# A change to a kernel

A Trainium2 kernel in raw Bass. Each change is traced through the code before it is run; then its result is given, and at the end why.

## The inputs

From the reference program:

~~~python
D_MODEL = 2048
BATCH = 1
SEQ = 1024
DEPTH = 1
DEC_BATCH = 8
DEC_SEQ = 4
PAST_LEN = 8192
PAGE_SIZE = 128
ML_H = 4
ML_W = D_MODEL // 2
ML_DH = ML_W // ML_H
SA_H = 4
SA_W = D_MODEL // 4
SA_DH = SA_W // SA_H
MEM_H = 4
MEM_W = D_MODEL // 4
MEM_DH = MEM_W // MEM_H
MIX_W = ML_W + SA_W + MEM_W
IDX_H = 8
IDX_D = 64
IDX_SCALE = (IDX_H * IDX_D) ** -0.5
TOPK_MAX = 256
N_MEM = 256
CHUNK = 64
Q_BLOCK = 128
ROPE_THETA = 10000.0
EPS = 1e-6
F32 = jnp.float32
IN_SPLITS = (
    ('ml_q', ML_W), ('ml_k', ML_W), ('ml_v', ML_W), ('ml_o', ML_W), ('ml_z', ML_W),
    ('ml_i', ML_H), ('ml_f', ML_H),
    ('sa_q', SA_W), ('sa_k', SA_W), ('sa_v', SA_W), ('sa_z', SA_W),
    ('idx_q', IDX_H * IDX_D), ('idx_k', IDX_D), ('idx_w', IDX_H),
    ('mem_q', MEM_W), ('mem_z', MEM_W),
)
IN_W = sum(w for _, w in IN_SPLITS)
kernel_name = 'hymba_mlstm_dsa_memory_decode_step'
_drawn_inputs = setup_inputs
def setup_inputs(seed: int = 0) -> dict:
    key = jax.random.key(seed)
    ks = jax.random.split(key, 24)
    n_pages = PAST_LEN // PAGE_SIZE
    n_used = DEC_BATCH * n_pages
    n_pool = n_used + (n_used + 3) // 4
    def nrm(k, shape, s=1.0):
        return s * jax.random.normal(k, shape, F32)
    page_table = jax.random.permutation(ks[10], n_pool)[:n_used].reshape(DEC_BATCH, n_pages).astype(jnp.int32)
    b_gates = jnp.concatenate([nrm(ks[14], (DEPTH, ML_H), 0.1), 3.0 + nrm(ks[15], (DEPTH, ML_H), 0.5)], axis=-1)
    return {
        'x_prompt': nrm(ks[0], (BATCH, SEQ, D_MODEL)),
        'x_sample': nrm(ks[1], (DEC_BATCH, DEC_SEQ, D_MODEL)),
        'state_mlstm_C': nrm(ks[2], (DEPTH, DEC_BATCH, ML_H, ML_DH, ML_DH), 0.05),
        'state_mlstm_n': nrm(ks[3], (DEPTH, DEC_BATCH, ML_H, ML_DH), 0.5),
        'state_mlstm_m': nrm(ks[4], (DEPTH, DEC_BATCH, ML_H)),
        'cache_k': nrm(ks[5], (DEPTH, n_pool, PAGE_SIZE, SA_H, SA_DH)),
        'cache_v': nrm(ks[6], (DEPTH, n_pool, PAGE_SIZE, SA_H, SA_DH)),
        'cache_kidx': nrm(ks[7], (DEPTH, n_pool, PAGE_SIZE, IDX_D)),
        'cache_mem_k': nrm(ks[8], (DEPTH, DEC_BATCH, N_MEM, MEM_H, MEM_DH)),
        'cache_mem_v': nrm(ks[9], (DEPTH, DEC_BATCH, N_MEM, MEM_H, MEM_DH)),
        'page_table': page_table,
        'mem_prompt': nrm(ks[11], (BATCH, N_MEM, D_MODEL)),
        'g_pre': 1.0 + nrm(ks[12], (DEPTH, D_MODEL), 0.05),
        'w_in': nrm(ks[13], (DEPTH, D_MODEL, IN_W), D_MODEL ** -0.5),
        'b_gates': b_gates,
        'g_head': 1.0 + nrm(ks[16], (DEPTH, ML_W), 0.05),
        'w_mem_k': nrm(ks[17], (DEPTH, D_MODEL, MEM_W), D_MODEL ** -0.5),
        'w_mem_v': nrm(ks[18], (DEPTH, D_MODEL, MEM_W), D_MODEL ** -0.5),
        'g_mem': 1.0 + nrm(ks[19], (DEPTH, D_MODEL), 0.05),
        'w_out': nrm(ks[20], (DEPTH, MIX_W, D_MODEL), MIX_W ** -0.5),
        'g_post': 1.0 + nrm(ks[21], (DEPTH, D_MODEL), 0.05),
    }
def setup_inputs(seed=0):
    import zlib
    import numpy as np
    out = dict(_drawn_inputs(seed))
    spreads = {}
    factors = {}
    for name, (base, spread) in spreads.items():
        noise = np.random.default_rng([zlib.crc32(name.encode()), seed]).standard_normal(out[name].shape)
        drawn = base * np.exp(spread * noise) if base else spread * noise
        out[name] = jnp.asarray(drawn.astype(out[name].dtype))
    for name, factor in factors.items():
        out[name] = (out[name] * factor).astype(out[name].dtype)
    return out
~~~

## The kernel

This version passes the check below. Parts that the changes do not touch are left out, as marked.

~~~python
import math
from contextlib import ExitStack
import numpy as np
import concourse.bass as bass
from concourse import mybir
F32 = mybir.dt.float32
I32 = mybir.dt.int32
U32 = mybir.dt.uint32
BF16 = mybir.dt.bfloat16
ALU = mybir.AluOpType
ACT = mybir.ActivationFunctionType
AX = mybir.AxisListType.X
P = 128
D = 2048
KT = D // P
SEQ = 1024
DEC_B, DEC_T = 8, 4
NS = DEC_B * DEC_T
TOK = SEQ + NS
QT = SEQ // P
ML_H, ML_D = 4, 256
ML_W = ML_H * ML_D
CHUNK = P
NCH = SEQ // CHUNK
H, DH = 4, 128
# ... lines 26 to 43 left out
T_Q, T_K, T_MQ, T_IQ, T_IK, T_SLOTS = 0, 4, 8, 12, 16, 17
# ... lines 45 to 69 left out
class Program:
    def __init__(self, nc, ins, outs):
        self.nc, self.ins, self.outs = nc, ins, outs
# ... lines 73 to 78 left out
    def queue_sems(self, name, n):
        return [self.outer.enter_context(self.nc.semaphore(f"{name}{j}")) for j in range(n)]
# ... lines 81 to 93 left out
    def sems(self, name, n):
        return [self.sem(f"{name}{j}") for j in range(n)]
    def sb(self, name, shape, dt=F32, at=None):
        return (at or self.outer).enter_context(self.nc.sbuf_tensor(name, shape, dt))
    def ps(self, name, shape, at, dt=F32):
# ... lines 99 to 116 left out
        S = k.sem
        T = lambda name, shape: k.sb("gate_" + name, shape, F32, at=st)
        self.k = k
        self.loaded, self.steps, self.acted, self.ready, self.order, self.stored = (
            S("gates_loaded"), S("gate_steps"), S("gate_act"), S("gate_rows_ready"), S("gate_order"), S("gates_stored"))
# ... lines 122 to 124 left out
        k, ins, g_in = self.k, self.k.ins, self.loaded
# ... lines 126 to 161 left out
        order = Order(dve, self.order)
# ... lines 163 to 221 left out
        at = 0
# ... lines 223 to 250 left out
def project_index(k):
    nc, ins, outs = k.nc, k.ins, k.outs
    S = k.sem
# ... lines 254 to 265 left out
    (k.pti_in,), (k.wcol_in,), k.pages = k.queue_sems("pti_loaded", 1), k.queue_sems("wcol_loaded", 1), k.queue_sems("pages_loaded", 2)
    ROWS = QT + 3
    with ExitStack() as st:
# ... lines 269 to 273 left out
        area = k.area
# ... lines 275 to 287 left out
        gain = area[:, 4 * D:5 * D]
# ... lines 289 to 293 left out
        at = 7 * TOK
# ... lines 295 to 326 left out
        def _(sp):
# ... lines 328 to 379 left out
            sp.dma_start(gain, ins["g_pre"][0:1, :].partition_broadcast(P)).then_inc(gains, 16)
# ... lines 381 to 385 left out
            for n in range(2, ROWS):
                load_x(n)
                if n == 5:
                    sp.dma_start(gain_mem, ins["g_mem"][0:1, :].partition_broadcast(P)).then_inc(gmem_in, 16)
# ... lines 390 to 489 left out
        def _(act):
# ... lines 491 to 514 left out
            def keep_group(n, g):
# ... lines 516 to 527 left out
                act.dma_start(k.headT[:, T_IQ:T_IK, at_], keep_at[:, 0:4, 0:r]).then_inc(r_stored, 16)
                act.dma_start(k.headT[0:IDX_D, T_IK, at_], keep_at[0:IDX_D, 4, 0:r]).then_inc(r_stored, 16)
# ... lines 530 to 644 left out
def select(k):
    nc, ins, outs = k.nc, k.ins, k.outs
    S = k.sem
# ... lines 648 to 653 left out
    ki_in, q_in, q_free = S("kiT_loaded"), k.sems("qiT_loaded", 2), S("qiT_free")
    dots, relus, accs, biased = S("dots_ready"), S("relu_ready"), S("score_summed"), S("score_biased")
    order_sem = S("select_dve_order")
    causal_ready, sel_ready, (sel_out,) = S("causal_ready"), S("selection_ready"), k.queue_sems("selection_stored", 1)
    (causal_out,) = k.queue_sems("causal_stored", 1)
    counted, bias_set, limits_set, search_sem = k.sems("span_counted", 2), k.sems("search_bias_set", 2), S("limits_set"), S("search_order")
    cand_ready, starts_ready, list_ready, gc_ready = (
        S("cand_ready"), S("list_starts_ready"), S("merged_list_ready"), S("rid_clamped"))
    cand_out, vals_in, lists_in, list_out, list_in = k.queue_sems("selected_dma", 5)
    k_in, k_free, qb_in = k.queue_sems("k_gathered", 4), S("k_free"), k.queue_sems("qb_loaded", 2)
    dots_s, wz_ready, table_in = S("key_dots_ready"), S("wz_ready"), S("page_table_loaded")
    q_loaded, product, decoded = k.sems("quarter_loaded", 5), S("product_ready"), S("quad_decode_ready")
    first_read, sums_read, decode_read = S("first_products_read"), S("sums_read"), S("quad_decode_copied")
    w_sums, x_sums, shaped = S("weight_sums"), S("row_sums"), S("quad_shaped")
    quad_out, decode_out = k.sems("quad_stored", 4), S("quad_decode_stored")
# ... lines 669 to 676 stand in the diff
    def place_in_group(n):
        return (n % 8) // 2 + 4 * (n % 2)
# ... lines 679 to 681 left out
    k.mk = flat[:, 0:2 * HW].rearrange("p (c n) -> p c n", c=2)
    k.mkd = flat[:, 2 * HW:12 * HW].rearrange("p (u c n) -> p u c n", u=5, c=2)
# ... lines 684 to 689 stand in the diff
        pout = k.sb("pout_b", [P, 6, 512], at=st)
        pout_dec = k.sb("pout_dec", [P, P], at=st)
# ... lines 692 to 694 left out
        f1, f2 = flat[:, 14336:16384], k.area[:, 8192:10240]
        ki = [flat[:, 8192:16384], k.area[:, 0:8192]]
# ... lines 697 to 703 left out
        causal = spare[:, :].rearrange("p (t n) -> p t n", t=2)
# ... lines 705 to 776 left out
        def _(sp):
# ... lines 778 to 783 left out
            sp.dma_start(ktn[0:64, :], k.headT[0:IDX_D, T_IK, SEQ:TOK]).then_inc(const, 16)
            for s2 in range(2):
                sp.dma_start(kiT[64 * s2:64 * s2 + 64, :], k.headT[0:IDX_D, T_IK, 0:SEQ]).then_inc(ki_in, 16)
            for name, dst in (("new_bias", nbias), ("qrel", qrel), ("slot0", slot0), ("cand_base", cbase)):
                sp.dma_start(dst[:], ins[name][:, :]).then_inc(small, 16)
            sp.dma_start(kpos[:], ins["kpos"][0:1, :].partition_broadcast(P)).then_inc(small, 16)
            sp.dma_start(new0[:], ins["new_ids"][0:1, 0:2 * NS].partition_broadcast(P)).then_inc(small, 16)
            sp.dma_start(iw[:, :, :], k.proj[2 * P:SEQ, C_IW:C_MQ].rearrange("(i p) h -> p i h", p=P)
                         ).then_inc(small, 16)
            for tile, u in ((2, 0), (3, 1)):
                sp.dma_start(qiT[:, u, :, :], k.headT[:, T_IQ:T_IK, tile * P:(tile + 1) * P]).then_inc(q_in[u], 16)
# ... lines 795 to 857 left out
            def quad(n):
# ... lines 859 to 866 left out
                if n + 1 == NQ:
                    sp.dma_start(k.mk, outs["prompt_mem_k"].rearrange("(c p) n -> p c n", p=P)).then_inc(k.mk_in, 16)
# ... lines 869 to 873 left out
                if n + 1 == NQ:
                    for b in range(2):
                        sp.dma_start(k.mvd[:, 2 * b:2 * b + 2, :], ins["cache_mem_v"][b].rearrange("(c p) n -> p c n", p=P)
                                     ).then_inc(k.mvd_in, 16)
# ... lines 878 to 884 left out
                    store_quad(n, 2, t)
                sp.wait_ge(product, 28 * n + 24)
# ... lines 887 to 892 stand in the diff
                for t in range(4):
                    store_quad(n, 3, t)
                if n + 1 == NQ:
                    sp.wait_ge(product, 28 * n + 28)
                    sp.dma_start(k.v, outs["prompt_v"].rearrange("(c p) n -> p c n", p=P)).then_inc(k.keys_in, 16)
            for n in range(NQ):
                quad(n)
                if fq.column(n) == C_SV + 0:
                    stored_by(n + 1)
                    sp.dma_start(outs["prompt_v"][:, :], k.proj[0:SEQ, C_SV:C_SV + HW]).then_inc(v_out, 16)
                    sp.dma_start(outs["sample_v"][:, :], k.proj[SEQ:TOK, C_SV:C_SV + HW]).then_inc(v_out, 16)
                if n == IDS_IN - 2:
                    sp.wait_ge(sel_out, 16 * 10)
                    sp.dma_start(ptb.rearrange("p b j -> p (b j)"),
                                 ins["page_table"].rearrange("(o b) j -> o (b j)", o=1).partition_broadcast(P)
# ... lines 908 to 912 left out
                if n == ROTARY_IN + 3:
                    sp.wait_ge(kq_stored, 16 * (N_TILES + 1))
                    sp.wait_ge(v_out, 32)
                    for t in range(DEC_T):
                        for dst, src in ((k.kn4, outs["sample_k"]), (k.vn4, outs["sample_v"])):
                            sp.dma_start(dst[t, :, :, :], src.rearrange("(b t) c -> b t c", t=DEC_T)[:, t:t + 1, :]
                                         .to_broadcast([DEC_B, DEC_T, HW])).then_inc(k.new_stored, 16)
            stored_by(NQ)
        @block.gpsimd
        def _(pool):
# ... lines 923 to 937 left out
            for t in range(2):
                nc.gpsimd.dma_start(k.sel[t * P:(t + 1) * P, 0:512], causal[:, t, :]).then_inc(causal_out, 16)
# ... lines 940 to 1157 left out
        def _(act):
# ... lines 1159 to 1196 left out
            def keep_groups(q):
# ... lines 1198 to 1208 left out
                act.dma_start(k.headT[:, 0:top, at_], keep_at[:, 0:top, 0:r]).then_inc(r_stored, 16)
# ... lines 1210 to 1248 left out
        def _(dve):
# ... lines 1250 to 1412 left out
            def key_dots(n):
# ... lines 1414 to 1417 left out
                if n >= 2:
                    dve.wait_ge(dots_s, n - 1)
                nc.vector.tensor_tensor(prod[:, n % 2, :], kg[:, c, :], qb[:, q, :], ALU.mult).then_inc(k_free, 1)
                dve.wait_ge(k_free, n + 1)
                nc.vector.tensor_reduce(k.sck[:, n % 2, 4 * (n // 2):4 * (n // 2) + 4],
                                        prod[:, n % 2, :].rearrange("p (h d) -> p h d", h=H), AX, ALU.add
                                        ).then_inc(dots_s, 1)
# ... lines 1425 to 1500 left out
O_W = 512
O_B = D // O_W
A_UNITS = QT * H
A_LAG = 6
def attend_bc(k):
    nc, ins, outs = k.nc, k.ins, k.outs
    S = k.sem
    keys_in, mkd_in, mvd_in = k.keys_in, k.mkd_in, k.mvd_in
    mv_in, small_in, order_sem = S("mem_v_loaded"), S("decode_small_loaded"), S("attend_order")
    mk_turned, mk_kept = S("memk_turned"), S("memk_kept")
# ... lines 1511 to 1529 stand in the diff
    m_dotted, m_max, m_ready, m_turned, m_kept, m_mixed, m_finished = (
        S("mem_dots"), S("mem_max"), S("mem_p"), S("mem_p_turned"), S("mem_pT_kept"), S("mem_pv"), S("mem_head_finished"))
    h_turned, h_kept, bc_done, evacuated = S("h_turned"), S("hT_kept"), S("bc_bank_ready"), S("bc_bank_copied")
    HT = KT // 2
    k.w_a = lambda b: k.area[:, HT * O_W * b:HT * O_W * (b + 1)].rearrange("p (c n) -> p c n", c=HT)
    QUADS = 16
    FIRST_QUAD = 6
    with ExitStack() as st:
        T = lambda name, shape, dt=F32: k.sb("at_" + name, shape, dt, at=st)
# ... lines 1539 to 1544 left out
        z = k.area[:, 8192:10240].rearrange("p (u j n) -> p u j n", u=2, j=2)
        bias = k.shared[:, 2048:4096].rearrange("p (u n) -> p u n", u=2)
        lg, p, pT = (k.shared[:, 1024 * j:1024 * (j + 1)] for j in (4, 5, 6))
# ... lines 1548 to 1554 stand in the diff
        mkd = [k.mkd[:, b, :, :] for b in range(5)]
        vg = T("vg", [P, 8, HW])
# ... lines 1557 to 1559 left out
        nprod, nd = T("nprod", [P, DEC_T, DH]), T("nd", [P, DEC_T])
        nid, eq = T("nid", [P, DEC_T, 2 * NS]), T("eq", [P, DEC_T, 2 * NS])
# ... lines 1562 to 1572 stand in the diff
        def width(s):
            return (s // H + 1) * P
        def wide(n):
            return max(0, n - 4 * H)
        def group(s):
            return s - A_LAG if 0 <= s - A_LAG < A_UNITS else None
# ... lines 1579 to 1581 left out
        def _(sp):
            def load(t):
                rows, u = slice(t * P, (t + 1) * P), t % 2
                sp.dma_start(qT[:, u, :, :], k.headT[:, T_Q:T_Q + H, rows]).then_inc(loaded[u], 16)
                sp.dma_start(mq[:, u, :, :], k.headT[:, T_MQ:T_MQ + H, rows]).then_inc(loaded[u], 16)
# ... lines 1587 to 1593 stand in the diff
            sp.dma_start(nid[:, :, :].rearrange("p a b -> p (a b)"), ins["new_ids"][0:1, :].partition_broadcast(P)
                         ).then_inc(small_in, 16)
            sp.dma_start(hm[:], ins["head_pick"][:, :]).then_inc(small_in, 16)
            sp.dma_start(qr[:], k.sq.rearrange("t (h d) -> (t h) d", h=H)).then_inc(small_in, 16)
            sp.wait_ge(k.new_stored, 16 * 2 * DEC_T)
# ... lines 1599 to 1605 left out
            for b in range(2, DEC_B):
                sp.dma_start(mvd[:, 2 * b:2 * b + 2, :], ins["cache_mem_v"][b].rearrange("(c p) n -> p c n", p=P)
# ... lines 1608 to 1613 stand in the diff
                cs = slice(b * O_W, (b + 1) * O_W)
                sp.dma_start(w[:, :, cs], ins["w_out"][ML_W:D, cs].rearrange("(c p) n -> p c n", p=P)
                             ).then_inc(w_in[b], 16)
            for s in slots:
# ... lines 1618 to 1623 left out
                if n is not None:
                    sp.wait_ge(evacuated, n + 1)
                    sp.dma_start(k.y_part[n // O_B * P:(n // O_B + 1) * P, n % O_B * O_W:(n % O_B + 1) * O_W],
                                 out[:, n % 2, :]).then_inc(y_out[n % 2], 16)
# ... lines 1628 to 1631 left out
                if s == FIRST_QUAD + QUADS + 2:
                    sp.wait_ge(quad_done, QUADS)
                    for j, c in enumerate((C_SZ, C_MZ)):
                        sp.dma_start(zd[:, j, :], k.proj[SEQ:TOK, c:c + HW]).then_inc(zd_in, 16)
# ... lines 1636 to 1639 left out
                if s == A_UNITS + 1:
                    sp.wait_ge(finished, A_UNITS)
                    sp.wait_ge(m_finished, A_UNITS)
                    sp.dma_start(units.r12, k.grows[2:5, :, :].rearrange("a h t -> (a h) t")).then_inc(units.rows_in, 16)
                    for j, c in enumerate((C_Q, C_K)):
                        sp.dma_start(k.area[0:NS, 8192 + ML_W * j:8192 + ML_W * (j + 1)], k.proj[SEQ:TOK, c:c + ML_W]
                                     ).then_inc(k.dqk_in, 16)
                    sp.dma_start(k.area[NS:2 * NS, 8192 + ML_W:8192 + 2 * ML_W].rearrange("t (h c n) -> t h c n", h=ML_H, c=2)[:, :, 0, :],
                                 k.proj[SEQ:TOK, C_K:C_K + ML_W].rearrange("t (h c n) -> t h c n", h=ML_H, c=2)[:, :, 1, :]
# ... lines 1649 to 1654 stand in the diff
                                     ).then_inc(k.w_a_in[b], 16)
                    units.load(sp, 2)
                if s == A_UNITS + 3:
                    units.load(sp, 3)
            n = A_UNITS - 1
            sp.wait_ge(evacuated, n + 1)
# ... lines 1661 to 1668 stand in the diff
                j, c = q // 2, q % 2
                if q >= 2:
# ... lines 1671 to 1678 left out
        def _(pe):
            pe.wait_ge(k.mk_in, 16)
# ... lines 1681 to 1685 left out
            def turn_mkd(b):
                if b < 5:
                    pe.wait_ge(mkd_in[b], 16)
                else:
                    pe.wait_ge(mkd_late[b - 5], 16)
# ... lines 1691 to 1707 left out
            pe.wait_ge(dmq_set, 2)
# ... lines 1709 to 1731 left out
            pe.wait_ge(mvd_in, 16 * DEC_B)
# ... lines 1733 to 1764 left out
            def multiply(n, half):
                t, b = n // O_B, n % O_B
                if half == 0:
                    pe.wait_ge(h_kept, H * (t + 1))
                    pe.wait_ge(w_in[b], 16)
# ... lines 1770 to 1776 left out
            def turn_h(s):
                pe.wait_ge(finished, s + 1)
                pe.wait_ge(m_finished, s + 1)
                pe.wait_ge(kept_v, wide(min(s + 2, A_UNITS)))
# ... lines 1781 to 1825 left out
            pe.wait_ge(keys_in, 32)
# ... lines 1827 to 1853 left out
            pe.wait_ge(evacuated, A_UNITS)
# ... lines 1855 to 1860 left out
        def _(act):
# ... lines 1862 to 1898 left out
            def keep_h(s):
                t, h = s // H, s % H
                act.wait_ge(h_turned, s + 1)
                if t >= 2:
                    act.wait_ge(bc_done, (t - 1) * O_B)
# ... lines 1904 to 1910 left out
            def evacuate(n):
                act.wait_ge(bc_done, n + 1)
                if n >= 2:
                    act.wait_ge(y_out[n % 2], 16 * (n // 2))
# ... lines 1915 to 1933 left out
        def _(dve):
            order = Order(dve, order_sem)
            nc.vector.memset(dmq_of[:], 0.0).then_inc(dmq_set, 1)
            order(nc.vector.memset(ones[:], 1.0))
            dve.wait_ge(dmq_in, 16)
            dve.wait_ge(dmq_set, 1)
            nc.vector.tensor_copy(dmq_of[:, :, :].rearrange("p h (b x) -> p h b x", x=36)[:, :, :, 0:DEC_T],
                                  dmq[:, :, :].rearrange("p h (b t) -> p h b t", t=DEC_T)).then_inc(dmq_set, 1)
# ... lines 1942 to 1949 left out
            nc.vector.memset(spread[:], 0.0).then_inc(masks, 1)
# ... lines 1951 to 2071 left out
V1 = ML_D + 1
UNITS = NCH * ML_H
UNIT_WORDS = 4 * (4 * ML_D + V1 + 2 * P)
class UnitBuffers:
    def __init__(self, k):
        def take(first, words):
            return k.shared[:, first:first + 4 * words]
        at = [0]
# ... lines 2080 to 2084 left out
        self.v = take(at[4], V1).rearrange("p (r n) -> p r n", r=4)
        self.rows = take(at[5], 2 * P).rearrange("p (r a t) -> p r a t", r=4, a=2)
        self.r12 = k.shared[0:3 * ML_H, UNIT_WORDS:UNIT_WORDS + TOK]
        self.loaded = k.queue_sems("unit_loaded", 4)
        (self.rows_in,) = k.queue_sems("gate_rows_loaded", 1)
    def load(self, sp, n):
        k, c, h, r = self.k, n // ML_H, n % ML_H, n % 4
        at = slice(c * P, (c + 1) * P)
# ... lines 2093 to 2097 left out
        sp.dma_start(self.rows[:, r, :, :], k.grows[0:2, h:h + 1, at].rearrange("a o t -> o a t").partition_broadcast(P)
                     ).then_inc(self.loaded[r], 16)
LAG = 5
DEC = DEC_B * ML_H
def mix_out(k):
# ... lines 2103 to 2109 stand in the diff
    g_in, x_in, y_in, y_out = S("g_post_loaded"), S("x_loaded"), k.sems("y_part_loaded", 2), k.sems("y_stored", 2)
    filled, order_sem = S("ones_and_zeros"), S("mix_dve_order")
# ... lines 2112 to 2115 left out
        S("inv_denominator"), S("h_squares"), S("h_mean"), S("h_rstd"), S("a_ready"))
    zg_ready, gg_ready = S("z_gain"), S("output_gate")
# ... lines 2118 to 2125 stand in the diff
    d_wide, q_slot, k_slot, d_col, d_kv, d_num, d_c, d_n = (
        S("dec_slot_cleared"), S("dec_q_slot"), S("dec_k_slot"), S("dec_n_in"), S("dec_kv"), S("dec_num"),
        S("dec_state"), S("dec_n_out"))
    d_stored = k.sems("state_stored", 8)
# ... lines 2130 to 2137 left out
    HT = KT // 2
    LATE = 10
    K_SCALE = ML_D ** -0.5
    with ExitStack() as st:
        T = lambda name, shape: k.sb("mo_" + name, shape, F32, at=st)
# ... lines 2143 to 2145 left out
        dots_at, num_at = dn[:, 0:P], dn[:, P:P + V1]
        flat = k.w[:, :, :, :].rearrange("p u c n -> p (u c n)")
        w_late = flat[:, 0:8192].rearrange("p (b c n) -> p b c n", b=2, c=HT)
        w = [k.w_a(0), k.w_a(1), w_late[:, 0, :, :], w_late[:, 1, :, :]]
        xin, y, g = k.area[:, 8192:10240], flat[:, 8192:12288].rearrange("p (u n) -> p u n", u=2), flat[:, 12288:14336]
        hT, junk = flat[:, 14336:16384].rearrange("p (u c t) -> p u c t", u=2, c=HT), T("junk", [P, O_W])
        gq, same_row = T("g_post_quarters", [P, O_W]), T("same_row", [P, P])
# ... lines 2153 to 2167 stand in the diff
        dee, ddt, dsd = (T(n, [NS, P]) for n in ("dec_ee", "dec_dt", "dec_sd"))
        dq, dk = xin[0:NS, 0:ML_W], xin[0:NS, ML_W:2 * ML_W]
# ... lines 2170 to 2176 stand in the diff
        def decode_step(s):
            return s - 1 if 0 <= s - 1 < DEC else None
# ... lines 2179 to 2181 left out
        def _(sp):
            def load_part(c):
# ... lines 2184 to 2197 stand in the diff
            for j in range(8):
                sp.dma_start(ds[:, j, :, 0:ML_D], state_of(ins["state_mlstm_C"], j // ML_H, j % ML_H)
                             ).then_inc(d_state_in[j], 16)
            for s in slots:
                if LATE - 3 <= s <= LATE:
                    for h in (s - LATE + 3,):
                        at = slice(NS * h, NS * (h + 1))
                        hd = slice(h * ML_D, (h + 1) * ML_D)
                        sp.dma_start(do[at, :], k.proj[SEQ:TOK, C_O + h * ML_D:C_O + (h + 1) * ML_D]).then_inc(dg_in, 16)
                        sp.dma_start(dz[at, :], k.proj[SEQ:TOK, C_Z + h * ML_D:C_Z + (h + 1) * ML_D]).then_inc(dg_in, 16)
                        sp.dma_start(dgain[at, :], ins["g_head"][0:1, hd].partition_broadcast(NS)).then_inc(dg_in, 16)
                        sp.dma_start(demn[at, :], k.grows[3, h:h + 1, SEQ:TOK].rearrange("o t -> t o")).then_inc(dg_in, 16)
                        cs = slice(O_W * h, O_W * (h + 1))
                        sp.dma_start(gq[at, :], ins["g_post"][0:1, cs].partition_broadcast(NS)).then_inc(gq_in, 16)
# ... lines 2212 to 2219 stand in the diff
                    load_part(1)
# ... lines 2221 to 2224 left out
                if s >= LAG + 4 and (s - LAG) % O_B == 0:
                    c = (s - LAG) // O_B - 1
                    sp.wait_ge(y_ready, c + 1)
                    sp.dma_start(outs["y_prompt"][c * P:(c + 1) * P, :], y[:, c % 2, :]).then_inc(y_out[c % 2], 16)
                    if c + 1 < QT:
                        sp.dma_start(xin[:, :], ins["x_prompt"][(c + 1) * P:(c + 2) * P, :]).then_inc(x_in, 16)
                if s >= LAG + 5 and (s - LAG - 1) % O_B == 0 and (s - LAG - 1) // O_B + 1 < QT:
                    c = (s - LAG - 1) // O_B - 1
                    sp.wait_ge(y_out[c % 2], 16 * (c // 2 + 1))
                    load_part(c + 2)
                m = decode_step(s)
                if m is not None:
                    sp.wait_ge(d_n, m + 1)
                    sp.dma_start(state_of(outs["sample_C"], m // ML_H, m % ML_H), ds[:, m % 8, :, 0:ML_D]
                                 ).then_inc(d_stored[m % 8], 16)
                    if m >= 1 and m - 1 + 8 < DEC:
                        b, h = (m - 1) // ML_H, (m - 1) % ML_H
                        sp.wait_ge(d_stored[(m - 1) % 8], 16 * ((m - 1) // 8 + 1))
                        sp.dma_start(ds[:, (m - 1) % 8, :, 0:ML_D], state_of(ins["state_mlstm_C"], b + 2, h)
                                     ).then_inc(d_state_in[(m - 1) % 8], 16)
# ... lines 2245 to 2255 left out
            sp.dma_start(outs["sample_n"].rearrange("b h d -> (b h) d"), nout[:, :]).then_inc(states_out, 16)
            sp.wait_ge(y_ready, QT)
            sp.dma_start(outs["y_prompt"][SEQ - P:SEQ, :], y[:, (QT - 1) % 2, :]).then_inc(y_out[(QT - 1) % 2], 16)
            for b in range(O_B):
                sp.dma_start(xin[NS * b:NS * (b + 1), 0:O_W], ins["x_sample"][:, O_W * b:O_W * (b + 1)]).then_inc(x_in, 16)
# ... lines 2261 to 2264 left out
            for u in range(2):
                sp.wait_ge(y_out[u], 16 * (QT // 2))
# ... lines 2267 to 2269 left out
            sp.wait_ge(dec_out, 16 * O_B)
        @block.vector
        def _(dve):
# ... lines 2273 to 2306 left out
            def update(n):
# ... lines 2308 to 2311 left out
                for x in range(2):
                    nc.vector.scalar_tensor_tensor(state[:, h, x, :], state[:, h, x, :], dkb[:, h, c:c + 1],
                                                   kv[x][:, 0:V1], ALU.mult, ALU.add).then_inc(c_done, 1)
# ... lines 2315 to 2323 left out
            def mean(c):
                dve.wait_ge(squared, c * O_B + O_B)
# ... lines 2326 to 2328 left out
            def final(c):
                dve.wait_ge(o_rooted, c + 1)
                dve.wait_ge(gained, c * O_B + O_B)
# ... lines 2332 to 2334 left out
            def slots_for(b):
# ... lines 2336 to 2342 left out
                for h in range(ML_H):
                    j, m = 4 * u + h, b * ML_H + h
                    dve.wait_ge(d_state_in[j], 16 * (b // 2 + 1))
                    nc.vector.tensor_copy(ds[:, j, :, ML_D:V1], nT[:, :, m:m + 1]).then_inc(d_col, 1)
            def bring_forward(m):
# ... lines 2348 to 2351 left out
                for x in range(2):
                    nc.vector.scalar_tensor_tensor(ds[:, j, x, :], ds[:, j, x, :], dkb[:, h, 8 + b:9 + b],
# ... lines 2354 to 2363 stand in the diff
            for x in (cols[:, 0:NCH, 2, :], cols[0:2 * NS, NCH, 2, :]):
                nc.vector.tensor_scalar(x, x, K_SCALE, None, ALU.mult).then_inc(cols_kept, 1)
            dve.wait_ge(n_turned, 1)
            nc.vector.tensor_copy(nT[:].rearrange("p c n -> p (c n)"), th[:, 0:2 * NS]).then_inc(d_kept, 1)
# ... lines 2368 to 2374 stand in the diff
                        scaled_q(s + 1)
                    if s == 0:
# ... lines 2377 to 2381 left out
                        for h in range(ML_H):
                            order(nc.vector.tensor_tensor(dqT[:, 2 * h:2 * h + 2, :], dqT[:, 2 * h:2 * h + 2, :],
                                                          rowd[:, 1, h, :].unsqueeze(1).to_broadcast([P, 2, NS]), ALU.mult))
# ... lines 2385 to 2412 left out
                    if s == LATE + 4:
                        dve.wait_ge(dg_in, 16 * 4 * ML_H)
                        order.step(nc.vector.tensor_tensor(dz[:, :], dz[:, :], do[:, :], ALU.mult))
                        nc.vector.tensor_tensor(dz[:, :], dz[:, :], dgain[:, :], ALU.mult).then_inc(d_gate, 1)
                    if s == UNITS + 1:
# ... lines 2418 to 2425 left out
                        nc.vector.tensor_copy(nout[:, :], kv0[0:NS, 0:ML_D]).then_inc(dn_ready, 1)
# ... lines 2427 to 2438 left out
            dve.wait_ge(gq_in, 16 * 2 * O_B)
            order.step(nc.vector.tensor_tensor(dy[:, :], dy[:, :], gq[:, :], ALU.mult))
            dve.wait_ge(totalled, 1)
            nc.vector.tensor_scalar(ms[:, 0, 0:1], acc1[:, 0:1], 1.0 / D, EPS, ALU.mult, ALU.add).then_inc(meaned, 1)
            dve.wait_ge(o_rooted, QT + 1)
            dve.wait_ge(x_in, 16 * (QT + O_B))
# ... lines 2445 to 2447 left out
        def _(act):
# ... lines 2449 to 2465 left out
            def out_square(n):
                c, b = n // O_B, n % O_B
# ... lines 2468 to 2472 left out
                nc.scalar.activation(junk[:, :], y[:, c % 2, b * O_W:(b + 1) * O_W], ACT.Square,
                                     accum_out=ss[:, c % 2, b:b + 1]).then_inc(squared, 1)
            def keep_h(n):
                c, h = n // ML_H, n % ML_H
                act.wait_ge(h_turned, n + 1)
                if c >= 2:
# ... lines 2479 to 2486 stand in the diff
            nc.scalar.activation(cols[0:2 * NS, NCH].rearrange("p a h -> p (a h)"),
                                 acc1[0:2 * NS, 12 * NCH:12 * (NCH + 1)], ACT.Copy).then_inc(cols_kept, 1)
            act.wait_ge(cols_kept, 2)
# ... lines 2490 to 2520 left out
        def _(pool):
            def log_decay(n):
# ... lines 2523 to 2526 left out
                nc.gpsimd.tensor_tensor(ee[:, n % 2, :], rows[:, n % 4, 0, :], cmask[:], ALU.add).then_inc(e_ready, 1)
            def weighted(n):
# ... lines 2529 to 2531 left out
                nc.gpsimd.tensor_tensor(kw[:, n % 2, :], kk[:, n % 4, :], cols[:, c, 2, h:h + 1].to_broadcast([P, ML_D]),
# ... lines 2533 to 2538 stand in the diff
                                        ).then_inc(zg_ready, 1)
# ... lines 2540 to 2546 left out
            def gain_of(n):
                c, cs = n // O_B, slice(n % O_B * O_W, (n % O_B + 1) * O_W)
# ... lines 2549 to 2552 left out
            def out_root(c):
# ... lines 2554 to 2560 stand in the diff
                        nc.gpsimd.dma_start(w[b], ins["w_out"][0:ML_W, b * O_W:(b + 1) * O_W]
                                            .rearrange("(c p) n -> p c n", p=P)).then_inc(w_in[b], 16)
                if s == 2:
                    nc.gpsimd.dma_start(g[:], ins["g_post"][0:1, :].partition_broadcast(P)).then_inc(g_in, 16)
# ... lines 2565 to 2568 left out
                if s == -1:
                    for h in range(ML_H):
                        nc.gpsimd.tensor_tensor(dee[:, h * NS:(h + 1) * NS], rowd[0:NS, 0, h, :], dmask[:], ALU.add
                                                ).then_inc(d_e, 1)
                    pool.wait_ge(cols_kept, 4)
                    pool.wait_ge(d_in, 48)
# ... lines 2575 to 2608 left out
        def _(pe):
# ... lines 2610 to 2658 left out
            def multiply(n, half):
                c, b = n // O_B, n % O_B
                if half == 0:
                    pe.wait_ge(h_kept, ML_H * (c + 1))
                    pe.wait_ge(w_in[b], 16)
# ... lines 2664 to 2667 left out
                    else:
                        pe.wait_ge(cols_kept, 2)
# ... lines 2670 to 2700 left out
            last.then_inc(cols_turned, 1)
            for s in slots:
                if s + 2 < UNITS:
                    turn(s + 2)
                if s == -2:
                    pe.wait_ge(n_in, 16)
# ... lines 2707 to 2710 left out
                    pe.wait_ge(d_in, 48)
# ... lines 2712 to 2755 left out
                if s == 0:
                    pe.wait_ge(d_sd, 1)
                    pe.wait_ge(dv_in, 32)
# ... lines 2759 to 2770 left out
            pe.wait_ge(gq_in, 16 * 2 * O_B)
            nc.tensor.matmul(acc1[:, 0:1], same_row[:, :], ss[:, 0, 0:1], start=True, stop=True).then_inc(totalled, 1)
def build(nc, ins, outs):
    k = Program(nc, ins, outs)
    with k.outer, nc.allow_non_contiguous_dma("small tables change layout on their way"):
        k.w_in_v = ins["w_in"].rearrange("(c p) n -> p c n", p=P)
        k.proj = k.scratch("proj", [TOK, IN_W])
        k.headT = k.scratch("headT", [P, T_SLOTS, TOK])
# ... lines 2779 to 2789 left out
        k.grows = k.scratch("gate_rows", [5, ML_H, TOK])
        k.gdecay = k.scratch("gate_decay", [ML_H, 16])
# ... lines 2792 to 2795 left out
        k.area = k.sb("area", [P, 5 * D])
        k.y_part = k.scratch("y_of_groups_b_c", [SEQ, D])
        k.y_part_dec = k.scratch("y_of_groups_b_c_decode", [P, O_W])
        with ExitStack() as ws:
            k.w = k.sb("w", [P, 2, KT, 512], at=ws)
            with ExitStack() as xs:
                k.xT = k.sb("xT", [P, KT, TOK], at=xs)
# ... lines 2803 to 2805 left out
                    k.memT = k.sb("memT", [P, KT, N_MEM], at=ms)
                    k.run(project_index)
# ... lines 2808 to 2813 stand in the diff
    pos = np.concatenate([np.arange(SEQ), np.tile(PAST + np.arange(DEC_T), DEC_B)]).astype(np.float32)
    def rot(half):
# ... lines 2816 to 2825 left out
    tok = np.arange(TOK)
    chunk_start = np.where(tok < SEQ, tok % CHUNK == 0, tok % DEC_T == 0)
    s_, t_ = np.arange(NS)[:, None], np.arange(NS)[None]
    return {
        "not_first": (1.0 - chunk_start).astype(np.float32)[None],
        "dec_first": np.where((tok >= SEQ) & chunk_start, -1e30, 0.0).astype(np.float32)[None],
        "causal": np.where(row[:, None] <= row[None], 0.0, -1e30).astype(np.float32),
        "dec_causal": np.where((s_ // DEC_T == t_ // DEC_T) & (s_ <= t_), 0.0, -1e30).astype(np.float32),
        "dec_row_of": (np.arange(NS)[:, None] // DEC_T == np.arange(DEC_B)[None]).astype(np.float32),
# ... lines 2835 to 2874 left out
    ins = {n: nc.dram_tensor(f"in_{n}", a.shape, mybir.dt.from_np(a.dtype), kind="ExternalInput").ap()
           for n, a in arrays.items()}
# ... lines 2877 to 2880 left out
~~~

## The check

Each version is built for the chip and then run in the instruction-level simulator with its race detector on. The run must end, and the outputs must be finite and agree with the reference within bounds. A version can fail by a data race, a semaphore race, a deadlock, NaN or inf, wrong values, a read of memory that it has not written, or a refusal by the build. The simulator fills memory that was never written with NaN and refuses most reads of bytes that still belong to an earlier tile. The race detector takes semaphore waits and drains, with what follows from them, as order. Queue order serves between TensorE's matmuls and transposes, except in the row-tile case below; on another engine it does not order a compute instruction's write after an earlier compute instruction's read, whatever the distance. It also counts as data races, when nothing orders them, two engines on one PSUM bank and 32-partition quadrant, reads included; two matmuls from different row tiles of one tiling mode into one bank and quadrant; and two Pool instructions in which different Q7 cores both read or both write the same 16 partitions, the cores being counted from each operand's start partition. A wait on an engine's compute instruction covers its earlier compute instructions. Most reads of SBUF or PSUM bytes last written under another tensor's name are refused, padding included.

## Change 1, to the kernel above

~~~diff
--- before.py
+++ after.py
@@ -669,8 +669,8 @@
     r_loaded, mq_in, sa_done, sa_ord = k.sems("rot_loaded", 2), S("dec_mq_loaded"), S("sa_rotated"), S("sa_rotary_order")
     g_turned, g_kept, r_stored, (kq_stored,), v_out = (
         S("group_turned"), S("group_kept"), S("rot_stored"), k.queue_sems("roped_stored", 1), S("v_stored"))
-    (k.new_stored,), (k.mk_in,), (k.mvd_in,), (k.keys_in,) = (
-        k.queue_sems(x, 1) for x in ("new_kv_stored", "memk_loaded", "dec_memv_loaded", "keys_loaded"))
+    (k.new_stored,), (k.mk_in,), (k.mvd_in,), (k.keys_in,), (k.dmq_in,) = (
+        k.queue_sems(x, 1) for x in ("new_kv_stored", "memk_loaded", "dec_memv_loaded", "keys_loaded", "dec_mq_turned_loaded"))
     k.mkd_in = k.queue_sems("dec_memk_loaded", 5)
     UNITS = 32
     NQ = fq.N
@@ -684,6 +684,7 @@
     k.mvd = flat[:, 12 * HW:(12 + 2 * DEC_B) * HW].rearrange("p (a n) -> p a n", n=HW)
     k.kT = k.area[:, 0:H * SEQ].rearrange("p (h n) -> p h n", h=H)
     k.v = k.area[:, H * SEQ:H * SEQ + QT * HW].rearrange("p (c n) -> p c n", c=QT)
+    k.dmq = k.area[:, 5 * D - H * NS:5 * D].rearrange("p (h t) -> p h t", h=H)
     with ExitStack() as st:
         bank = [k.ps(f"sbank{j}", [P, 512], st) for j in range(8)]
         rbank = bank[5:7]
@@ -887,6 +888,8 @@
                 load_next(n, "12")
                 if n + 1 == NQ:
                     sp.wait_ge(r_stored, 16 * N_TILES)
+                    sp.wait_ge(dots_s, 2 * NS)
+                    sp.dma_start(k.dmq[:, :, :], k.headT[:, T_MQ:T_MQ + H, SEQ:TOK]).then_inc(k.dmq_in, 16)
                     sp.dma_start(k.kT, k.headT[:, T_K:T_K + H, 0:SEQ]).then_inc(k.keys_in, 16)
                 store_quad(n, 2, 3)
                 load_after(n, 2)
@@ -1511,19 +1514,21 @@
     lk_ready, lk_turned, pd_max, pd_exp, pd_ready, pd_turned, masks = (
         S("dec_logits"), S("dec_logits_turned"), S("dec_max"), S("dec_exp"), S("dec_p_ready"), S("dec_p_turned"),
         S("dec_p_spread"))
-    mkd_late, dmq_in, dmq_set = k.sems("dec_memk_late", DEC_B - 5), S("dec_mq_loaded"), S("dec_mq_spread")
+    mkd_late, dmq_in, dmq_set = k.sems("dec_memk_late", DEC_B - 5), k.dmq_in, S("dec_mq_spread")
     mkd_turned, mkd_kept_a, mkd_kept_v, mdots = (
         S("dec_memk_turned"), S("dec_memk_by_act"), S("dec_memk_by_dve"), S("dec_mem_dots"))
     pm_max, pm_exp, pm_ready, pm_turned, pm_spread = (
         S("dec_mem_max"), S("dec_mem_exp"), S("dec_mem_p"), S("dec_mem_p_turned"), S("dec_mem_p_spread"))
     dec_clear, closed, vn_in = S("dec_banks_read"), S("dec_sum_closed"), S("dec_new_v_loaded")
     v_in, quad_done = k.queue_sems("v_gathered", 8), S("dec_quad_done")
+    (k.consts_in,), (k.n_in,) = (k.queue_sems(x, 1) for x in ("mlstm_consts", "dec_n_loaded"))
     k.w_a_in, (k.dqk_in,) = k.queue_sems("w_a_loaded", O_B), k.queue_sems("dec_qk_loaded", 1)
     out_ready, out_mid, od_in, zd_in, od_ready = (
         S("dec_out"), S("dec_out_stored"), S("dec_out_loaded"), S("dec_z_loaded"), S("dec_out_gated"))
     od_turned, od_kept = S("dec_out_turned"), S("dec_out_kept")
     loaded = k.sems("tile_loaded", 2)
-    w_in, y_out = k.sems("w_bc_loaded", O_B), k.sems("y_part_stored", 2)
+    w_in = k.sems("w_bc_loaded", O_B)
+    k.y_part_out = y_out = k.queue_sems("y_part_stored", 2)
     dotted, read, max_ready, p_ready = S("sa_dots"), S("sa_dots_read"), S("sa_max"), S("sa_p")
     p_turned, kept_a, kept_v, mixed, finished = (
         S("sa_p_turned"), S("sa_pT_by_act"), S("sa_pT_by_dve"), S("sa_pv"), S("sa_head_finished"))
@@ -1548,7 +1553,7 @@
         k.units = units = UnitBuffers(k)
         pm, pmT = T("pm", [P, N_MEM]), T("pmT", [P, N_MEM])
         ho, hT = T("ho", [P, 2, 2, DH]), T("hT", [P, 2, HT, P])
-        w, out = k.w[:, :, :, :].rearrange("p u c n -> p (u c n)").rearrange("p (j n) -> p j n", j=HT), T("bc_out", [P, 2, O_W])
+        w, out = k.w[:, :, :, :].rearrange("p u c n -> p (u c n)").rearrange("p (j n) -> p j n", j=HT), k.bc_out
         nm, rs, rr, mx, mnm, mrs, mrr = (T(x, [P, 2]) for x in ("nm", "rs", "rr", "mx", "mnm", "mrs", "mrr"))
         mk, mvd = k.mk, k.mvd
         flat = k.w[:, :, :, :].rearrange("p u c n -> p (u c n)")
@@ -1562,11 +1567,11 @@
         eqh = T("eqh", [P, DEC_T * NS, H])
         ones, hm, stat = T("ones", [P, 2]), T("hm", [P, H]), T("dec_stats", [P, 8])
         spread = T("p_spread", [P, 2, 4, 288])
-        dmq = T("dec_mqT", [P, H, NS])
+        dmq = k.dmq
         dmq_of = T("dec_mqT_spread", [P, H, 36 * DEC_B])
         mkdT, pmd = flat[:, 28 * HW:32 * HW].rearrange("p (u h n) -> p u h n", u=2, h=H), T("pmd", [P, N_MEM])
         ob, oc = T("ob", [P, DH]), T("oc", [P, DH])
-        hTd = T("dec_hT", [P, HT, NS])
+        hTd = spread[:, 0, 0, 0:HT * NS].rearrange("p (c t) -> p c t", c=HT)
         od, zd = vg[0:NS, 0:2, :], vg[0:NS, 2:4, :]
         block = st.enter_context(nc.Block())
         slots = range(A_UNITS + A_LAG)
@@ -1587,7 +1592,6 @@
                 for j, c in enumerate((C_SZ, C_MZ)):
                     sp.dma_start(z[:, u, j, :], k.proj[rows, c:c + HW]).then_inc(loaded[u], 16)
                 sp.dma_start(bias[:, u, 0:(t + 1) * P], k.sel[rows, 0:(t + 1) * P]).then_inc(loaded[u], 16)
-            sp.dma_start(dmq[:, :, :], k.headT[:, T_MQ:T_MQ + H, SEQ:TOK]).then_inc(dmq_in, 16)
             def load_mkd(b):
                 sp.dma_start(mkd[b % 5], ins["cache_mem_k"][b].rearrange("(c p) n -> p c n", p=P)
                              ).then_inc(mkd_late[b - 5], 16)
@@ -1608,6 +1612,7 @@
                              ).then_inc(mvd_in, 16)
             sp.dma_start(mv[:, :, :], outs["prompt_mem_v"].rearrange("(c p) n -> p c n", p=P)).then_inc(mv_in, 16)
             load(0)
+            sp.wait_ge(dmq_set, 2)
             load(1)
             sp.wait_ge(closed, 1)
             for b in range(O_B):
@@ -1649,6 +1654,17 @@
                                  ).then_inc(k.dqk_in, 16)
                     units.load(sp, 0)
                     units.load(sp, 1)
+                if s == A_UNITS - 1:
+                    sp.dma_start(k.cmask[:, :], ins["causal"][:, :]).then_inc(k.consts_in, 16)
+                    sp.dma_start(k.nin[:, :], ins["state_mlstm_n"].rearrange("b h d -> (b h) d")).then_inc(k.n_in, 16)
+                    sp.dma_start(k.rowd[:, :, :, :], k.grows[0:2, :, SEQ:TOK].rearrange("(o a) h t -> o a h t", o=1)
+                                 .partition_broadcast(P)).then_inc(k.consts_in, 16)
+                    sp.dma_start(k.dkb[:, :, :].rearrange("p h c -> p (h c)"),
+                                 k.gdecay[:, :].rearrange("(o h) c -> o (h c)", o=1).partition_broadcast(P)
+                                 ).then_inc(k.consts_in, 16)
+                    sp.dma_start(k.dmask[:, :], ins["dec_causal"][:, :]).then_inc(k.consts_in, 16)
+                    for x in range(2):
+                        sp.dma_start(k.drow[NS * x:NS * (x + 1), :], ins["dec_row_of"][:, :]).then_inc(k.consts_in, 16)
                 if s == A_UNITS + 2:
                     for b in range(2):
                         sp.dma_start(k.w_a(b), ins["w_out"][0:ML_W, b * O_W:(b + 1) * O_W].rearrange("(c p) n -> p c n", p=P)
@@ -1661,8 +1677,6 @@
             sp.dma_start(k.y_part[SEQ - P:SEQ, D - O_W:D], out[:, n % 2, :]).then_inc(y_out[n % 2], 16)
             sp.wait_ge(evacuated, A_UNITS + 1)
             sp.dma_start(k.y_part_dec[:, :], out[:, 0, :]).then_inc(y_out[0], 16)
-            sp.wait_ge(y_out[0], 16 * (A_UNITS // 2 + 1))
-            sp.wait_ge(y_out[1], 16 * (A_UNITS // 2))
         @block.gpsimd
         def _(pool):
             for q in range(QUADS):
@@ -2103,7 +2117,7 @@
     nc, ins, outs = k.nc, k.ins, k.outs
     S = k.sem
     units = k.units
-    consts_in, cols_turned, cols_kept = S("mlstm_consts"), S("gate_cols_turned"), S("gate_cols_kept")
+    consts_in, cols_turned, cols_kept = k.consts_in, S("gate_cols_turned"), S("gate_cols_kept")
     rows_in, loaded = units.rows_in, units.loaded
     w_in = k.w_a_in
     gq_in = S("g_post_quarters_loaded")
@@ -2118,8 +2132,8 @@
     h_turned, h_kept, out_done, scaled, squared = (
         S("h_turned"), S("hT_kept"), S("out_bank_ready"), S("out_scaled"), S("out_squared"))
     gained, meaned, o_rooted, y_ready = S("out_gained"), S("out_mean"), S("out_rstd"), S("y_ready")
-    dv_in, dg_in = S("dec_v_loaded"), S("dec_gates_loaded")
-    d_in, d_state_in, n_in = k.dqk_in, k.sems("state_loaded", 8), S("dec_n_loaded")
+    gain_in, dv_in, dg_in = S("head_gain_loaded"), S("dec_v_loaded"), S("dec_gates_loaded")
+    d_in, d_state_in, n_in = k.dqk_in, k.sems("state_loaded", 8), k.n_in
     n_turned, d_turned, d_kept, d_dots, d_e, d_dt, d_sd, d_kw = (
         S("dec_n_turned"), S("dec_qk_turned"), S("dec_kept"), S("dec_dots"), S("dec_log_decay"), S("dec_decay"),
         S("dec_weights"), S("dec_weighted_k"))
@@ -2153,15 +2167,15 @@
         ss, ms = T("out_squares", [P, 2, O_B]), T("out_stats", [P, 2, 2])
         q, kk, o, z, v, rows = units.q, units.kk, units.o, units.z, units.v, units.rows
         cols = T("cols", [P, NCH + 1, 3, ML_H])
-        dkb, cmask, gain = T("decay_everywhere", [P, ML_H, 16]), T("causal", [P, P]), T("gain", [P, ML_W])
+        dkb, cmask, gain = k.dkb, k.cmask, T("gain", [P, ML_W])
         state = T("state", [P, ML_H, 2, V1])
         kT, qs = T("kT", [P, 2, 2, P]), T("qs", [P, 2, 2, P])
         ee, dt, sd = (T(n, [P, 2, P]) for n in ("ee", "dt", "sd"))
         kw, gg, a = T("kw", [P, 2, ML_D]), T("gg", [P, 2, ML_D]), T("a", [P, 2, ML_D])
         small, hjunk, nrow = T("small", [P, 2, 4]), T("hjunk", [P, ML_D]), T("nrow", [2 * ML_H, P])
         r12 = units.r12
-        ds, rowd = T("dec_states", [P, 8, 2, V1]), T("dec_rows_everywhere", [P, 2, ML_H, NS])
-        dmask, drow = T("dec_mask", [NS, NS]), T("dec_row_of", [2 * NS, DEC_B])
+        ds, rowd = T("dec_states", [P, 8, 2, V1]), k.rowd
+        dmask, drow = k.dmask, k.drow
         dqT, dkT = T("dec_qT", [P, 8, NS]), T("dec_kT", [P, 8, NS])
         dq1, dk1 = T("dec_q_slot", [P, 2, ML_H, 2, NS]), T("dec_k_slot", [2 * NS, 2, P])
         dv, dkw = T("dec_v", [2 * NS, ML_H, V1]), T("dec_kw", [2 * NS, ML_H, P])
@@ -2170,7 +2184,7 @@
         dk_of = xin[0:2 * NS, ML_W:2 * ML_W].rearrange("p (h c n) -> p h c n", h=ML_H, c=2)
         do, dz, dgain = T("dec_o", [P, ML_D]), T("dec_z", [P, ML_D]), T("dec_gain", [P, ML_D])
         demn, dsmall, da = T("dec_exp_minus_m", [P, 1]), T("dec_small", [P, 4]), T("dec_a", [P, ML_D])
-        nin, nT, nnT, nout = T("n_in", [NS, ML_D]), T("nT", [P, 2, NS]), T("nnT", [P, 2, NS]), T("n_out", [NS, ML_D])
+        nin, nT, nnT, nout = k.nin, T("nT", [P, 2, NS]), T("nnT", [P, 2, NS]), T("n_out", [NS, ML_D])
         zero, dy = T("zero", [NS, NS]), k.shared[:, UNIT_WORDS:UNIT_WORDS + O_W]
         block = st.enter_context(nc.Block())
         slots = range(-2, UNITS + LAG)
@@ -2184,14 +2198,7 @@
                 sp.dma_start(y[:, c % 2, :], k.y_part[c * P:(c + 1) * P, :]).then_inc(y_in[c % 2], 16)
             def state_of(x, b, h):
                 return x[b, h].rearrange("(c p) v -> p c v", p=P)
-            sp.dma_start(nin[:, :], ins["state_mlstm_n"].rearrange("b h d -> (b h) d")).then_inc(n_in, 16)
-            sp.dma_start(rowd[:, :, :, :], k.grows[0:2, :, SEQ:TOK].rearrange("(o a) h t -> o a h t", o=1)
-                         .partition_broadcast(P)).then_inc(consts_in, 16)
-            sp.dma_start(dkb[:, :, :].rearrange("p h c -> p (h c)"),
-                         k.gdecay[:, :].rearrange("(o h) c -> o (h c)", o=1).partition_broadcast(P)).then_inc(consts_in, 16)
-            sp.dma_start(dmask[:, :], ins["dec_causal"][:, :]).then_inc(consts_in, 16)
-            for x in range(2):
-                sp.dma_start(drow[NS * x:NS * (x + 1), :], ins["dec_row_of"][:, :]).then_inc(consts_in, 16)
+            sp.dma_start(gain[:, :], ins["g_head"][0:1, :].partition_broadcast(P)).then_inc(gain_in, 16)
             for x in range(2):
                 sp.dma_start(dv[NS * x:NS * (x + 1), :, 0:ML_D],
                              k.proj[SEQ:TOK, C_V:C_V + ML_W].rearrange("t (h d) -> t h d", h=ML_H)).then_inc(dv_in, 16)
@@ -2212,8 +2219,11 @@
                         sp.dma_start(same_row[at, :].rearrange("p (j q) -> p j q", j=O_B),
                                      ins["ident"][0:NS, 0:NS].unsqueeze(1).to_broadcast([NS, O_B, NS])).then_inc(gq_in, 16)
                 if s == LATE + 1:
+                    sp.wait_ge(k.y_part_out[0], 16 * (A_UNITS // 2 + 1))
                     sp.dma_start(dy[:, :], k.y_part_dec[:, :]).then_inc(dy_in, 16)
                 if s == 2:
+                    sp.wait_ge(k.y_part_out[0], 16 * (A_UNITS // 2 + 1))
+                    sp.wait_ge(k.y_part_out[1], 16 * (A_UNITS // 2))
                     load_part(0)
                 if s == 5:
                     sp.wait_ge(cols_turned, 1)
@@ -2354,10 +2364,10 @@
                                                    kv[x][:, 0:V1], ALU.mult, ALU.add).then_inc(d_c, 1)
                 dve.wait_ge(d_c, 2 * m + 2)
                 nc.vector.tensor_copy(nnT[:, :, m:m + 1], ds[:, j, :, ML_D:V1]).then_inc(d_n, 1)
-            order(nc.vector.memset(state[:], 0.0))
             order(nc.vector.memset(v[:, :, ML_D:], 1.0))
             order(nc.vector.memset(dv[:, :, ML_D:], 1.0))
             order(nc.vector.memset(zero[:], 0.0))
+            order(nc.vector.memset(state[:], 0.0))
             order.then()
             dve.sem_inc(filled, 1)
             dve.wait_ge(cols_kept, 2)
@@ -2368,7 +2378,7 @@
             dve.wait_ge(d_turned, 1)
             for x, y_ in ((dqT, kv0), (dkT, kv1)):
                 nc.vector.tensor_copy(x[:].rearrange("p c n -> p (c n)"), y_[:, 0:8 * NS]).then_inc(d_kept, 1)
-            dve.wait_ge(consts_in, 112)
+            dve.wait_ge(consts_in, 96)
             for s in slots:
                 if s >= 0:
                     if s + 1 < UNITS and s >= 1:
@@ -2479,8 +2489,6 @@
                     act.wait_ge(out_done, (c - 1) * O_B)
                 nc.scalar.activation(hT[:, c % 2, 2 * h:2 * h + 2, :].rearrange("p j t -> p (j t)"), th[:, 0:2 * P],
                                      ACT.Copy).then_inc(h_kept, 1)
-            act.dma_start(cmask[:, :], ins["causal"][:, :]).then_inc(consts_in, 16)
-            act.dma_start(gain[:, :], ins["g_head"][0:1, :].partition_broadcast(P)).then_inc(consts_in, 16)
             act.wait_ge(cols_turned, 1)
             nc.scalar.activation(cols[:, 0:NCH].rearrange("p c a h -> p (c a h)"), acc1[:, 0:12 * NCH], ACT.Copy
                                  ).then_inc(cols_kept, 1)
@@ -2533,6 +2541,8 @@
                                         ALU.mult).then_inc(kw_ready, 1)
             def z_gate(n):
                 h = n % ML_H
+                if n == 0:
+                    pool.wait_ge(gain_in, 16)
                 if n >= 2:
                     pool.wait_ge(a_ready, n - 1)
                 nc.gpsimd.tensor_tensor(gg[:, n % 2, :], z[:, n % 4, :], gain[:, h * ML_D:(h + 1) * ML_D], ALU.mult
@@ -2554,7 +2564,7 @@
                 pool.wait_ge(meaned, c + 1)
                 nc.gpsimd.tensor_tensor(ms[:, c % 2, 1:2], ms[:, c % 2, 0:1], k.mhalf[:, :], ALU.pow
                                         ).then_inc(o_rooted, 1)
-            pool.wait_ge(consts_in, 112)
+            pool.wait_ge(consts_in, 96)
             for s in slots:
                 if s == 0:
                     for b in range(2, O_B):
@@ -2808,6 +2818,13 @@
                 k.run(select)
             with ExitStack() as ls:
                 k.shared = k.sb("attention_then_units", [P, UNIT_WORDS + TOK], at=ls)
+                k.bc_out = k.sb("bc_out", [P, 2, O_W], at=ls)
+                k.cmask = k.sb("mlstm_causal", [P, P], at=ls)
+                k.rowd = k.sb("dec_rows_everywhere", [P, 2, ML_H, NS], at=ls)
+                k.dkb = k.sb("decay_everywhere", [P, ML_H, 16], at=ls)
+                k.dmask = k.sb("dec_mask", [NS, NS], at=ls)
+                k.drow = k.sb("dec_row_of", [2 * NS, DEC_B], at=ls)
+                k.nin = k.sb("n_in", [NS, ML_D], at=ls)
                 k.run(attend_bc)
                 k.run(mix_out)
 def tables():
~~~

### Trace

1. The hunks, in order.
 - Select sems: adds `k.dmq_in`, a queue semaphore.
 - Select views: adds `k.dmq` at `k.area` words 5*2048-128 = 10112 to 10240.
 - Select SP, last quad: adds `wait_ge(dots_s, 64)` and the dmq load.
 - Attend sems: `dmq_in` becomes `k.dmq_in`; adds `k.consts_in` and `k.n_in`; `y_out` becomes queue sems `k.y_part_out`.
 - Attend buffers: `out` becomes `k.bc_out`, `dmq` becomes `k.dmq`, and `hTd` becomes a piece of `spread`.
 - Attend SP: removes the old dmq load, adds a wait on `dmq_set` before `load(1)`, adds six constant loads plus nin at s = 31, and removes the two final `y_out` waits.
 - Mix: constants come from `k`; `gain` gets its own semaphore and SP load; waits on `k.y_part_out` appear at s = 2 and LATE+1; 112 becomes 96 twice; the state memset moves last; the ACT loads go; `z_gate(0)` gets a wait.
 - Build: seven tensors under `ls`.

2. dmq source. The load reads `headT[:, 8:12, 1024:1056]`. It follows `wait_ge(r_stored, 16 * N_TILES)`. In `select`, `keep_groups` stores `headT[:, 0:top, at_]` with r_stored, and the neighbouring kT load relies on the same total. The definition of `top` is left out. The same full count is what makes tile-level completion usable, since each DMA adds 16.

3. dmq destination in select. Words 10112 to 10240 lie in `f2 = k.area[:, 8192:10240]`. kT takes 0 to 4096 and v takes 4096 to 8192, so neither overlaps. What reads f2 last? The users of f2 are in omitted lines. The new wait concerns `key_dots`: its result index `4 * (n // 2)` and pair `n % 2` over 32 groups of four columns give n = 0..63. Each reduce does `then_inc(dots_s, 1)`, so 64 means every reduce finished. Each reduce waits for `k_free` n+1, so every multiply that reads kg and qb is finished as well. If f2 holds those operands or the products, the write is ordered, since their gathers must have landed before these reads. No printed line shows another user of f2.

4. Can this SP wait deadlock? SP holds back (quarter 2, t 3) and the four stores of quarter 3. If DVE meets a key dot only after last-quad copies, those copies need `pout` slots. 5 results remain unstored: 1 + 4. The gathers come from the key lists, and where the qb loads are issued is left out. The PE weight loads for the last quad precede `product` 28n+24; `load_next(n, "12")` comes before this wait, and a last quad has no successor to load. No printed line makes DVE wait for something after the new wait.

5. dmq in attend. z is `[p, u=2, j=2, 512]` from 8192. z[:,0] is 8192 to 9216 and z[:,1,1] is 9728 to 10240, which covers dmq. `load(0)` writes only the first half. `load(1)` would overwrite dmq while DVE reads it. The DVE sequence is: memset `dmq_of` incs `dmq_set` to 1; wait `dmq_in` 16; `tensor_copy` reads dmq and incs to 2. SP waits for 2 before `load(1)`. The copy depends on nothing from `load(1)`, since its DMA was issued in select. That closes both the race and the cycle. The bytes are written and read under the name `area`.

6. `dmq_in` crosses a phase boundary. It is made by `queue_sems`, which enters `self.outer`, unlike `k.sem`. `mk_in` and `mvd_in` cross the same way. Only one DMA increments it: the old one is removed, so 16 is the full count.

7. hTd in `spread`. `spread` is `[P, 2, 4, 288]`; the piece 0:256 fits in 288 and gives `[P, 8, 32]`. Does any matmul still read spread when hTd is written? hTd holds the transposed decode output. The semaphore chain by name is dec_sum_closed, dec_out, its store, load, gate, `od_turned`, `od_kept`. An output row exists only once the spread probabilities have been consumed by the closed sum, and SP's z load for it waits `quad_done` QUADS. The writing line itself is left out, but the data dependence places it after these reads.

8. s = 31 loads. Slots run 0..37, so `s == A_UNITS - 1` occurs once. Destinations are the new `ls` tensors, which nothing in attend touches. Shapes: rowd `[P,2,4,32]` from grows[0:2], dkb `[P,64]` from `[4,16]`, dmask `[32,32]`, drow two halves of 32 rows, and nin `[32,256]`. grows is read again by `r12` two slots later, as before. All are SP plain copies into SBUF, which is legal for HWDGE.

9. Counts. cmask 16, rowd 16, dkb 16, dmask 16, drow 32: total 96. DVE and Pool both wait 96, the full count, so partial completions cannot satisfy it. nin uses `n_in` 16, and PE waits `pe.wait_ge(n_in, 16)`. gain left the group and is 16 on `gain_in`. It is read by `z_gate`, whose first call n = 0 waits, and later Pool reads follow that wait. It is SP's first DMA in mix and depends on nothing.

10. Removed final waits. Stores of `out` may be in flight when attend ends. Their source is now `k.bc_out` under `ls`, so mix tensors cannot reuse it. Consumers: `load_part(0)` at s = 2 waits y_part_out[0] ≥ 16*17 and [1] ≥ 16*16. Increments: n = 0..31 give 16 each, plus the decode store on [0], giving 17. `load_part(1)` and later loads follow on SP in program order behind the satisfied wait. `y_part_dec` at s = 11 also waits 17*16. Both sems are on outer, so they survive. No mix line writes bc_out or increments these sems.

11. Memset order. v, dv and zero now precede state; all stand before `order.then()` and `filled`. Each writes bytes separate from the others, so the published guarantee is unchanged.

12. Space in mix grows by bc_out, 4096 B. The other six tensors only move. Words: area 10240, w 16384, shared 4*1537+1056 = 7204, together 33828 (135312 B). Printed mix tensors including the moved ones: about 17577 words; with bc_out 18601 (74404 B). Total is 209716 B. The Trainium skill (SBUF) puts the usable space at about 208 KiB, leaving about 3,100 B for tensors in omitted lines. An identity of 512 B, a key-score table of 1024 B and small tables would fit, but the exact total cannot be formed. In attend the net growth is 4096+2976-4096-512-1024 = 1440 B. The attend total rests on omitted tensors. The printed ones and the probable qT, mq and mv come below mix.

13. Weighing. No printed line fails. Riskiest new access: the dmq piece of `area`, closed by `sp.wait_ge(dmq_set, 2)` in attend and by `wait_ge(dots_s, 2 * NS)` in select. What remains is the unseen use of f2 (race), the tight space (build) and the place of the last key dots (deadlock). The forecast is that the version passes.

Verdict before the run: it passes the check (chance of passing: 77 in 100).

### Result

The version passed the check. It also gave the right result on a Trainium2 chip.

## Why change 1 passed

A near version was refused by the build:

~~~text
AssertionError: ran out of SBUF while allocating tensor at_dec_hT (dt.float32[128, 8, 32]); need 1024B, have 96B (base=229248, top=229344)
  line 84, in run: stage(self)
  line 1574, in attend_bc: hTd = T("dec_hT", [P, HT, NS])
  line 1543, in <lambda>: T = lambda name, shape, dt=F32: k.sb("at_" + name, shape, dt, at=st)
  line 97, in sb: return (at or self.outer).enter_context(self.nc.sbuf_tensor(name, shape, dt))
~~~

From that version to this one:

~~~diff
--- before.py
+++ after.py
@@ -1572,5 +1572,5 @@
         mkdT, pmd = flat[:, 28 * HW:32 * HW].rearrange("p (u h n) -> p u h n", u=2, h=H), T("pmd", [P, N_MEM])
         ob, oc = T("ob", [P, DH]), T("oc", [P, DH])
-        hTd = T("dec_hT", [P, HT, NS])
+        hTd = spread[:, 0, 0, 0:HT * NS].rearrange("p (c t) -> p c t", c=HT)
         od, zd = vg[0:NS, 0:2, :], vg[0:NS, 2:4, :]
         block = st.enter_context(nc.Block())
~~~

The version holds because `hTd = spread[:, 0, 0, 0:HT * NS].rearrange(...)` allocates nothing. The near version's message gives the deciding rule, the allocator's limit. `at_dec_hT` needs 8 × 32 × 4 = 1024 B with base 229248 and top 229344, so 96 B are free and it is 928 B over.

Moving `bc_out` and the six constant tensors under `ls` keeps them allocated through `attend_bc`. That adds 4096 + 2976 B there; `at_bc_out` (4096 B) and `dec_mqT` (512 B) leave, a net 2464 B. Aliasing `hTd` saves 1024 B more, for a net 1440 B, and the last printed `T` allocations then end within the limit.

The alias fits, since 256 of 288 words are used. It is safe if the probabilities in `spread` have been read before `hTd` is written: the gated output needs the closed sum, and `sp.wait_ge(quad_done, QUADS)` precedes its z load. The write itself is left out; the pass reports no race. The other reused bytes, `k.dmq` inside z's second half, are kept by `sp.wait_ge(dmq_set, 2)` before `load(1)`. The early exit from the stage is covered by the waits on `k.y_part_out` for 272 and 256.

The trace in hindsight. Steps 5, 7, 9 and 10 decided it, closing the reused `dmq` and `hTd` bytes, the count of 96 and the late `y_part` waits. Step 12's arithmetic recounts: 17577 printed words, 209716 B, and growth in `attend_bc` of 1440 B. Its guess that the attend tensors "come below mix" has no support: the message shows only 96 B left in `attend_bc`, and the mix total stays unprinted. So the tightest place was left unweighed. Steps 2, 3, 4 and 7 rested on left-out lines: `top`, the users of `f2`, the place of the last key dots, and the write of `hTd`. The pass settles them for the check, and the correct chip result agrees.

To carry over. When tensors are lifted to an outer scope so that a later stage can be preloaded, sum the SBUF of the earlier stage that now carries them too, and for any scratch aliased to make room, find what orders its first write after the last read of the old contents.
